# A change to a kernel

A Trainium2 kernel in raw Bass. Each change is traced through the code before it is run; then its result is given, and at the end why.

## The inputs

From the reference program:

~~~python
D_MODEL = 1024
BATCH = 1
SEQ = 256
DEPTH = 2
CHUNK = 64
Q_BLOCK = 128
NORM_EPS = 1e-6
MAX_STREAM_OFFSET = 4096
GDN_HEADS = 8
GDN_DK = 128
GDN_DV = 128
CONV_WIDTH = 4
GDN_QKV = 2 * GDN_HEADS * GDN_DK + GDN_HEADS * GDN_DV
GDN_Z = GDN_HEADS * GDN_DV
MLA_HEADS = 8
MLA_Q_LORA = 384
MLA_KV_LORA = 256
MLA_NOPE = 128
MLA_ROPE = 64
MLA_V = 128
MLA_QK_DIM = MLA_NOPE + MLA_ROPE
ROPE_BASE = 10000.0
D_FF = 4 * D_MODEL
N_BRANCHES = 2
PROJ_SIZES = (GDN_QKV, GDN_Z, GDN_HEADS, GDN_HEADS, MLA_Q_LORA, MLA_KV_LORA, MLA_ROPE, N_BRANCHES * D_MODEL)
PROJ_WIDTH = GDN_QKV + GDN_Z + 2 * GDN_HEADS + MLA_Q_LORA + MLA_KV_LORA + MLA_ROPE + N_BRANCHES * D_MODEL
kernel_name = "hybrid_gdn_mla_sandwich_trunk"
~~~

The reference program's inputs, by name, type and shape:

~~~text
x: float32 [1, 256, 1024]
positions: int32 [1, 256]
w_in: float32 [2, 1024, 6864]
conv_w: float32 [2, 4, 3072]
A_log: float32 [2, 8]
dt_bias: float32 [2, 8]
gdn_norm_w: float32 [2, 128]
q_a_norm_w: float32 [2, 384]
w_uq: float32 [2, 384, 1536]
kv_a_norm_w: float32 [2, 256]
w_ukv: float32 [2, 256, 2048]
w_branch_a: float32 [2, 1024, 1024]
w_branch_b: float32 [2, 1024, 1024]
w_out: float32 [2, 1024, 1024]
pre_mix_norm_w: float32 [2, 1024]
post_mix_norm_w: float32 [2, 1024]
pre_ffn_norm_w: float32 [2, 1024]
post_ffn_norm_w: float32 [2, 1024]
w_ff1: float32 [2, 1024, 4096]
w_ff2: float32 [2, 4096, 1024]
~~~

## The kernel

This version passes the check below. Parts that the changes do not touch are left out, as marked.

~~~python
from contextlib import ExitStack
import math
import numpy as np
import concourse.bass as bass
from concourse import mybir
F32 = mybir.dt.float32
F32R = mybir.dt.float32r
I32 = mybir.dt.int32
ALU = mybir.AluOpType
ACT = mybir.ActivationFunctionType
AX = mybir.AxisListType.X
P = 128
DEPTH, D, S = 2, 1024, 256
KD = D // P
NT = S // P
H, DK = 8, 128
ROPE, QL, KVL = 64, 384, 256
KQ, KKV = QL // P, KVL // P
EPS = 1e-6
CHUNK = 64
QKV = 3 * H * DK
FF = 4 * D
KF = FF // P
PIECE = 1024
PI_BELOW = 3.1415925
RING = 4
QUAD = 32
PAIRS = [0, 2, 1, 3]
KK_BANK = [0, 1, 2, 0]
# ... lines 30 to 32 left out
PRE_MIX, POST_MIX, PRE_FFN, POST_FFN, CONV = 0, KD, 2 * KD, 3 * KD, 4 * KD
QA = CONV + 4 * (QKV // P)
KVA = QA + KQ
# ... lines 36 to 42 left out
def jobs_of_a_layer():
    jobs, n = [], 0
    for kind, numbers, pieces in (("lat", range(3), 2), ("k", range(1), 2), ("z", range(1), 2), ("k", range(1, 4), 2),
                                  ("z", range(1, 4), 2), ("v", range(2), 2), ("gate", range(1), 2), ("v", range(2, 4), 2),
# ... lines 47 to 53 stand in the diff
    return jobs, int(n)
# ... lines 55 to 63 stand in the diff
    if n < 0:
        return n + 1
    return sum(len([q for q in p if q <= n]) for _, _, p in JOBS)
# ... lines 67 to 73 stand in the diff
    def job(kind, i, after=None):
        o.append(("job", JOB[kind, i]))
        flush()
        if after:
            late.append((after, i))
# ... lines 79 to 130 left out
    for n, (kind, part, i) in enumerate(between):
# ... lines 132 to 174 left out
    o += [("pv", 5), ("lnexp", 2)]
    for i in range(4):
        job("ya", i)
# ... lines 178 to 188 stand in the diff
            o.append(("squares", 1))
        if i == 1:
            o.append(("norm", 1))
# ... lines 192 to 202 stand in the diff
def build(nc, x_in, pos_in, w_in, prm_in, cst_in, out):
    with ExitStack() as ctx:
# ... lines 205 to 209 left out
        def keep(name, shape, dtype=F32):
            t = at(name, shape, dtype, base[0])
            base[0] += (size(shape) + 31) // 32 * 32
            return t
        def psum(name):
            return ctx.enter_context(nc.psum_tensor(name, [P, 512], F32))
        xT = keep("xT", [P, KD, S])
        raw = [keep(f"raw{i}", [P, PIECE]) for i in range(RING)]
        whi = [keep(f"whi{i}", [P, PIECE], F32R) for i in range(RING)]
        wlo = [keep(f"wlo{i}", [P, PIECE], F32R) for i in range(RING)]
# ... lines 220 to 223 left out
        sq = [keep(f"sq{i}", [P, 512]) for i in range(2)]
        rn = [keep(f"rn{i}", [P, 512]) for i in range(2)]
        xm = keep("xm", [P, S])
        sm = keep("sm", [P, 14, 32])
        gcT = keep("gcT", [QUAD + 8, S], F32R)
# ... lines 229 to 234 stand in the diff
        KIB = 1024
        def ph(name, shape, kib, dtype=F32):
            assert R0 + kib * KIB + size(shape) <= nc.sbuf_usable_end, name
            return at(name, shape, dtype, R0 + int(kib * KIB))
        uh = ph("uh", [P, KD, S], 0, F32R)
        ul = ph("ul", [P, KD, S], 8, F32R)
# ... lines 241 to 247 left out
        DT = ph("DT", [P, 4, 4, P], 76)
        LT = ph("LT", [P, 4, 4, P], 60)
# ... lines 250 to 274 left out
        qd = ph("qd", [P, H, P], 128)
# ... lines 276 to 281 left out
        oh = ph("oh", [P, H, S], 91, F32R)
        ol = ph("ol", [P, H, S], 32, F32R)
# ... lines 284 to 286 left out
        ah = ph("ah", [P, H, S], 68, F32R)
        al = ph("al", [P, H, S], 76, F32R)
        hA = ph("hA", [P, KD, S], 16)
        hB = [ph(f"hB{i}", [P, 512], 24 + 2 * i) for i in range(2)]
        hh = ph("hh", [P, KD, S], 99, F32R)
# ... lines 292 to 298 stand in the diff
        fr = [ph(f"fr{i}", [P, 512], 80 + 2 * i) for i in range(4)]
        pos_i = ph("pos_i", [P, S], 40, I32)
        ang = ph("ang", [P, 5, S], 41)
        dense = [psum(f"dense{i}") for i in range(3)]
        sides = ctx.enter_context(nc.psum_tensor("sides", [P, 5, 512], F32))
        side = [sides[:, i, :] for i in range(5)]
        k_squares = [sq[0], sq[1], rn[0], rn[1]]
        ident = cst[:, C_ID:C_ID + P]
# ... lines 307 to 310 left out
        ones = cst[:, C_ONE:C_ONE + P]
        perm = cst[:, C_PERM:C_PERM + P]
        amask = cst[:, C_AM:C_AM + S]
        def over_heads(ap, n):
            return ap.rearrange("p (a w) -> p a w", a=1).broadcast_to([P, n, ap.shape[1]])
# ... lines 316 to 321 left out
        def broadcast_gates(half, t):
            return sides[:, 2 * half:2 * half + 2, :].rearrange("p b (e t c) -> p b e t c", e=2, t=NT)[:, :, :, t, :]
        def beta_places(ap):
# ... lines 325 to 330 stand in the diff
        s_tab, s_prm, s_in, s_out = S_("s_tab"), S_("s_prm"), S_("s_in"), S_("s_out")
        s_x = [S_(f"s_x{c}") for c in range(4)]
        s_sel, s_bias, s_trig, s_trig_a, s_sin = S_("s_sel"), S_("s_bias"), S_("s_trig"), S_("s_trig_a"), S_("s_sin")
        hi_ready, lo_ready, steps_done = S_("hi_ready"), S_("lo_ready"), S_("steps_done")
        act_evac, dve_evac = S_("act_evac"), S_("dve_evac")
        rises_per_layer = {}
        def signal(name, rises):
            s = S_(name)
            rises_per_layer[s.name] = rises
            return s
# ... lines 341 to 347 stand in the diff
        ab_ex, ab_w, ab_ln, ab_rc = (signal("ab_ex", 1), signal("ab_w", 2), signal("ab_ln", 1), signal("ab_rc", 1))
        ab_sp, ab_a, ab_g, gc_mm = (signal("ab_sp", 3), signal("ab_a", 2), signal("ab_g", 1), signal("gc_mm", 1))
        gc_copied, gc_exp, conv_mid, silu_done = (signal("gc_copied", 4), signal("gc_exp", 2), signal("conv_mid", 72), signal("silu_done", 12))
# ... lines 351 to 370 left out
        on_mm, on_r, on_o, on_z = (signal("on_mm", 4), signal("on_r", 8), signal("on_o", 4), signal("on_z", 4))
        on_hi, on_lo, qr_mm, qr_b = (signal("on_hi", 4), signal("on_lo", 4), signal("qr_mm", 2), signal("qr_b", 4))
        qr_out, sc_mm, sm_mask, sm_max = (signal("qr_out", 2), signal("sc_mm", 6), signal("sm_mask", 6), signal("sm_max", 6))
# ... lines 374 to 385 stand in the diff
            return (0, range(4 * n, 4 * n + 4)) if n < 2 else (1, range(2 * (n - 2), 2 * (n - 2) + 2))
        def conv_place(n):
# ... lines 388 to 392 left out
        def piece_width(n):
            kind = next(k for k, _, p in JOBS if n in p)
# ... lines 395 to 404 stand in the diff
            for what, n in ORDER:
                goal = max(seen, splits_wanted(l, what, n))
                splits_at.append(range(seen, goal))
# ... lines 408 to 412 left out
        def _(sp):
            def x_part(c):
                sp.dma_start(xT[:, 2 * c:2 * c + 2, :], x_in[:, 2 * c:2 * c + 2, :]).then_inc(s_x[c], 16)
            x_part(0)
            for n in range(DEPTH * NPIECE):
                sp.wait_ge(lo_ready, n + 1)
                sp.dma_start(raw[n % RING][:], w_in[n]).then_inc(loaded[n % RING], 16)
                if n == 0:
                    for c in range(1, 4):
# ... lines 422 to 429 stand in the diff
        def _(pe):
# ... lines 431 to 438 stand in the diff
                        pe.wait_ge(dve_evac, l * NDVE_EVAC + n)
            def piece(l, n):
                pe.wait_ge(lo_ready, l * NPIECE + n + 1 + RING)
                return whi[n % RING], wlo[n % RING]
            def chunk_products(bank, n, k0, kcount, cols, ahi, alo, first, last, total_k, need=None):
                h_, l_ = whi[n % RING], wlo[n % RING]
                nch = cols // P
                for k in range(kcount):
                    if need is not None:
                        need(k0 + k)
                    for c in range(nch):
                        ws = slice(k * cols + c * P, k * cols + (c + 1) * P)
                        o_ = bank[:, c * S:(c + 1) * S]
                        is_first = first and k == 0 and c == 0
                        is_last = last and k == kcount - 1 and c == nch - 1
                        mm(o_, h_[:, ws], ahi[:, k0 + k, :], start=is_first, stop=False, skip_group_check=True)
                        mm(o_, h_[:, ws], alo[:, k0 + k, :], start=False, stop=False, skip_group_check=True)
                        x_ = mm(o_, l_[:, ws], ahi[:, k0 + k, :], start=False, stop=is_last, skip_group_check=True)
                return x_
            def half(l, j):
                def need(k):
                    if j == JOB["k", 0] and k % 2 == 0:
                        pe.wait_ge(u_lo, due(l, u_lo, k // 2 + 1))
# ... lines 462 to 471 stand in the diff
                if kind in ("v", "q", "k", "z", "gate", "lat"):
                    a_, b_ = (xh, xl) if kind == "lat" else (uh, ul)
                    def need(k):
# ... lines 475 to 478 left out
                    for h_, n in enumerate(pieces):
                        if begun and h_ == 0:
                            continue
# ... lines 482 to 496 stand in the diff
                        r.then_inc(steps_done, 1)
                elif kind == "uq":
                    n = pieces[0]
# ... lines 500 to 503 left out
                    r.then_inc(steps_done, 1)
# ... lines 505 to 517 left out
                elif kind == "vt":
# ... lines 519 to 521 left out
                    for k in range(KKV):
                        a_, b_ = lath[:, k, t * P:(t + 1) * P], latl[:, k, t * P:(t + 1) * P]
                        ws = slice(k * 512, (k + 1) * 512)
# ... lines 525 to 527 left out
                    r.then_inc(steps_done, 1)
                elif kind == "ff1":
                    def need1(k):
                        if i == 0:
                            pe.wait_ge(fu_lo, due(l, fu_lo, k + 1))
                    for h_, n in enumerate(pieces):
# ... lines 534 to 546 stand in the diff
                for c in (0, 1, 4, 5) if w else (0, 1):
# ... lines 548 to 784 left out
            def pv(l, n):
# ... lines 786 to 791 left out
                for e, h in enumerate(hs):
                    o_ = side[3 + n % 2][:, e * P:(e + 1) * P]
                    for kt in range(qt + 1):
# ... lines 795 to 812 stand in the diff
                        do[what](l, n)
        @block.scalar
        def _(act):
            A = nc.scalar.activation
            def copy(o_, i_):
                return A(o_, i_, ACT.Copy)
            def split_hi(n):
                s = n % RING
                w = piece_width(n % NPIECE)
                act.wait_ge(loaded[s], (n // RING + 1) * 16)
                act.wait_ge(steps_done, n // NPIECE * NSTEP + steps_through(n % NPIECE - RING) + RING)
                copy(whi[s][:, 0:w], raw[s][:, 0:w]).then_inc(hi_ready, 1)
            def rsqrt(l, rises, n, out_, in_, scale, bias_exp, bias_ln=eps_col):
# ... lines 826 to 841 stand in the diff
                      scale=prm_all[:, l, PRE_MIX + e:PRE_MIX + e + 1]).then_inc(x_hi, 1)
# ... lines 843 to 849 stand in the diff
                    sq_(l, n)
            def norm(l, w):
# ... lines 852 to 855 left out
                A(rn[1][:, 0:S], side[0][:, 0:S], ACT.Ln, scale=1.0 / D, bias=eps_col).then_inc(rnorm, 1)
                act.wait_ge(rnorm, due(l, rnorm, 1))
                A(xm[:], rn[1][:, 0:S], ACT.Exp, bias=lneps_col).then_inc(x_mean, 1)
                A(rn[1][:, 0:S], rn[1][:, 0:S], ACT.Exp, scale=-0.5).then_inc(rnorm, 1)
                for c in range(4):
                    pair = slice(2 * c, 2 * c + 2)
                    act.wait_ge(pre_scaled, due(l, pre_scaled, c + 1))
                    copy(uh[:, pair, :], utmp[:, pair, :]).then_inc(u_hi, 1)
# ... lines 864 to 872 stand in the diff
                if part == 0:
                    act.wait_ge(ab_z, due(l, ab_z, 2))
                    A(sm[:, 1, :], sm[:, 0, :], ACT.Abs).then_inc(ab_abs, 1)
                    act.wait_ge(ab_abs, due(l, ab_abs, 1))
                    A(sm[:, 2, :], sm[:, 1, :], ACT.Exp, scale=-1.0).then_inc(ab_ex, 1)
                elif part == 1:
                    act.wait_ge(ab_w, due(l, ab_w, 1))
                    A(sm[:, 4, :], sm[:, 3, :], ACT.Ln).then_inc(ab_ln, 1)
                else:
                    act.wait_ge(ab_sp, due(l, ab_sp, 3))
                    A(sm[:, 8, :].rearrange("p (t n) -> p t n", t=NT)[:, :, 8:16],
# ... lines 884 to 892 stand in the diff
                    n = 4 * "kvq".index(kind) + i
                    dst, chunk0 = conv_place(n)
                    for c in range(2):
                        x_ = A(dst[:, 2 * (n % 4) + c, :], bank[:, c * S:(c + 1) * S], ACT.Identity,
                               scale=prm_all[:, l, CONV + 3 * (QKV // P) + chunk0 + c:CONV + 3 * (QKV // P) + chunk0 + c + 1])
                    x_.then_inc(tap0, 1)
                    if n >= 2:
                        act.wait_ge(conv_mid, due(l, conv_mid, 6 * (n - 1)))
                    copy(cb[n % 2][:], bank[:]).then_inc(act_evac, 1)
                elif kind == "lat":
                    if i < 2:
                        A(sq_kv[:] if i == 0 else sq_q[:, 0:512], bank[:], ACT.Square).then_inc(lat_sq, 1)
                    else:
                        A(sq_q[:, 512:768], bank[:, 0:S], ACT.Square).then_inc(lat_sq, 1)
                elif kind == "uq":
                    dst = qn[:, pair, :] if i < 4 else qr[:, 2 * (i - 4):2 * (i - 4) + 2, :]
                    copy(dst, bank[:]).then_inc(act_evac, 1)
                elif kind == "kn":
                    copy(kn[:, pair, :], bank[:]).then_inc(act_evac, 1)
                elif kind == "gate":
                    c = slice(2 * (i % 4), 2 * (i % 4) + 2)
                    A(gates[:, i // 4, c, :] if i else gate0[:], bank[:], ACT.Tanh, scale=0.5).then_inc(act_evac, 1)
                elif kind == "vt":
                    h0 = 4 * (i // 2)
                    if i == 0:
                        act.wait_ge(kr_out, due(l, kr_out, 2))
# ... lines 919 to 929 stand in the diff
                A(dst, dst, ACT.Silu).then_inc(silu_done, 1)
            def zsilu(l, i):
                z_ = zs[:, 2 * i:2 * i + 2, :]
                act.wait_ge(act_evac, l * NACT_EVAC + evacs_through(JOB["z", i])[1])
                A(z_, z_, ACT.Silu).then_inc(z_silu, 1)
            def ksq(l, i):
                act.wait_ge(silu_done, due(l, silu_done, i + 1))
                A(k_squares[i][:], kT[:, 2 * i:2 * i + 2, :].rearrange("p c s -> p (c s)"), ACT.Square).then_inc(ks_sq, 1)
# ... lines 938 to 1041 left out
            def pv(l, n):
# ... lines 1043 to 1045 left out
                copy(ah[:, hs[0]:hs[0] + nh, qt * P:(qt + 1) * P], side[3 + n % 2][:, 0:nh * P]).then_inc(pv_hi, 1)
            def exptanh(l, _):
                nc.scalar.preload_act_table_set("exp_and_others")
            def hsplit(l, i):
# ... lines 1050 to 1063 stand in the diff
            act.dma_start(cst[:, C_FREQ:NCST], cst_in[:, C_FREQ:NCST]).then_inc(s_tab, 16)
            act.wait_ge(s_x[1], 16)
            act.dma_start(cst[:, 0:C_FREQ], cst_in[:, 0:C_FREQ]).then_inc(s_in, 16)
# ... lines 1067 to 1075 left out
        @block.vector
        def _(dve):
# ... lines 1078 to 1084 stand in the diff
                s = n % RING
                w = piece_width(n % NPIECE)
                dve.wait_ge(hi_ready, n + 1)
                TT(wlo[s][:, 0:w], raw[s][:, 0:w], f32(whi[s][:, 0:w]), ALU.subtract).then_inc(lo_ready, 1)
            def col(l, n):
                return prm_all[:, l, n:n + 1]
            def x_low(l, e):
                dve.wait_ge(x_hi, due(l, x_hi, e + 1))
                STT(xl[:, e, :], xT[:, e, :], col(l, PRE_MIX + e), f32(xh[:, e, :]), ALU.mult, ALU.subtract).then_inc(x_lo, 1)
# ... lines 1094 to 1108 left out
                def low(c):
                    pair = slice(2 * c, 2 * c + 2)
                    dve.wait_ge(u_hi, due(l, u_hi, c + 1))
                    TT(ul[:, pair, :], utmp[:, pair, :], f32(uh[:, pair, :]), ALU.subtract).then_inc(u_lo, 1)
# ... lines 1113 to 1289 left out
            def sc(l, n):
# ... lines 1291 to 1307 left out
                TT(e_, e_, along(rs[:, 0:nh], w), ALU.mult).then_inc(sm_out, 1)
            def pv(l, n):
# ... lines 1310 to 1312 left out
                where = (slice(None), slice(hs[0], hs[0] + nh), slice(qt * P, (qt + 1) * P))
                TT(al[where], side[3 + n % 2][:, 0:nh * P].rearrange("p (e c) -> p e c", e=nh), f32(ah[where]),
# ... lines 1315 to 1323 stand in the diff
                if kind == "ya":
                    dve.wait_ge(act_evac, l * NACT_EVAC + evacs_through(JOB["gate", i])[1])
                    STT(hA[:, pair, :], gates[:, 0, pair, :] if i else gate0[:], 1.0, b2, ALU.add, ALU.mult).then_inc(dve_evac, 1)
                elif kind == "lat":
                    dve.wait_ge(lat_sq, due(l, lat_sq, i + 1))
                    for c in range(2 if i < 2 else 1):
                        x_ = TS(latT[:, 2 * i + c, :], bank[:, c * S:(c + 1) * S], col(l, KVA + c if i == 0 else QA + 2 * i - 2 + c),
                                None, ALU.mult)
# ... lines 1332 to 1344 stand in the diff
                    STT(hB[i % 2][:].rearrange("p (c s) -> p c s", c=2), gates[:, 1, pair, :], 1.0, b2, ALU.add,
                        ALU.mult).then_inc(dve_evac, 1)
                    dve.wait_ge(dve_evac, l * NDVE_EVAC + evacs_through(j)[1])
                    TT(hA[:, pair, :], hA[:, pair, :], hB[i % 2][:].rearrange("p (c s) -> p c s", c=2),
                       ALU.add).then_inc(h_sum, 1)
                elif kind == "ff1":
                    if i == 0:
                        dve.wait_ge(rnorm, due(l, rnorm, 4))
                    STT(fr[i % 4][:].rearrange("p (c s) -> p c s", c=2), b2, 0.0, over_heads(rn[1][:, 0:S], 2), ALU.max,
                        ALU.mult).then_inc(dve_evac, 1)
            def hsplit(l, i):
# ... lines 1356 to 1399 stand in the diff
            V.memset(lneps_col, math.log(EPS)).then_inc(s_bias, 1)
            dve.wait_ge(s_prm, 16)
# ... lines 1402 to 1408 left out
        def _(pool):
            G = nc.gpsimd.tensor_tensor
            def qd_(l, half):
# ... lines 1412 to 1414 left out
                G(qd[:, hs, :], qT[:, hs, P:2 * P], qd[:, hs, :], ALU.mult).then_inc(qd_out, 1)
            def sign(l, _):
                if l == 0:
                    pool.wait_ge(s_trig_a, 2)
                    nc.gpsimd.tensor_scalar(sinT[:], sinT[:], cst[:, C_FREQ + 1:C_FREQ + 2], None, ALU.mult).then_inc(s_sin, 1)
            def squares(l, _):
# ... lines 1421 to 1431 stand in the diff
                nc.gpsimd.memset(W64[0:QUAD, :, :, QUAD:2 * QUAD], 0.0).then_inc(w_zeroed, 1)
                for b in range(1, 4):
# ... lines 1434 to 1437 left out
                    pool.sem_inc(zero_turn, 1)
                    nc.gpsimd.memset(XT[QUAD * b:QUAD * (b + 1), :, :, 0:QUAD * b], 0.0).then_inc(xt_zeroed, 1)
                pool.wait_ge(xt_zeroed, due(l, xt_zeroed, 3))
            def osq(l, i):
                pair = slice(2 * i, 2 * i + 2)
                pool.wait_ge(o_sq, due(l, o_sq, i + 1))
                pool.wait_ge(q_sq, due(l, q_sq, i + 1))
                G(sq[i % 2][:], sq[i % 2][:], q2[:, pair, :].rearrange("p c s -> p (c s)"), ALU.add).then_inc(on_sq, 1)
            def osplit(l, i):
                o_ = oT[:, 2 * i:2 * i + 2, :].rearrange("p c s -> p (c s)")
                pool.wait_ge(on_o, due(l, on_o, i + 1))
                pool.wait_ge(z_silu, due(l, z_silu, 4))
                G(o_, o_, zs[:, 2 * i:2 * i + 2, :].rearrange("p c s -> p (c s)"), ALU.mult).then_inc(on_z, 1)
# ... lines 1451 to 1462 stand in the diff
                n_[0] += 1
# ... lines 1464 to 1467 left out
            t2 = round((turn - t1) * 2 ** 22) / 2 ** 22
# ... lines 1469 to 1475 stand in the diff
            for dst, shift, add in ((0, 0.25, 0.5 * math.pi), (1, 0.0, 0.0)):
                step(GS(A_(3), A_(2), 1.0 / turn, shift, ALU.mult, ALU.add))
# ... lines 1478 to 1514 left out
def blocks(w, k0, kn_, cols):
    a = w[k0 * P:(k0 + kn_) * P][:, cols]
    return a.reshape(kn_, P, -1).transpose(1, 0, 2).reshape(P, -1)
def lay_out_weights(w_in, w_uq, w_ukv, w_a, w_b, w_out, w_ff1, w_ff2):
# ... lines 1519 to 1524 left out
    pieces = []
    per_head = DK + ROPE
    for lyr in range(DEPTH):
        def wide(w, cols, kd=KD):
            for h_ in range(kd // 4):
                pieces.append(blocks(w, 4 * h_, 4, cols))
        krope = kr0 + r(ROPE)
        last = np.concatenate([w_in[lyr][:, np.concatenate([cq0 + 256 + r(128), krope, z0 + H * DK + r(2 * H)])],
                               np.zeros((D, 48), np.float32)], axis=1)
        for kind, i, _ in JOBS:
# ... lines 1535 to 1545 left out
            elif kind == "uq":
                if i < 4:
                    cols = np.concatenate([(2 * i + e) * per_head + r(DK) for e in range(2)])
                else:
# ... lines 1550 to 1559 stand in the diff
    for lyr in range(DEPTH):
        cols = [p[n][lyr].reshape(-1, P).T for n in ("pre_mix_norm_w", "post_mix_norm_w", "pre_ffn_norm_w", "post_ffn_norm_w")]
# ... lines 1562 to 1564 left out
        out.append(np.concatenate(cols, axis=1))
# ... lines 1566 to 1585 left out
~~~

## The check

Each version is built for the chip and then run in the instruction-level simulator with its race detector on. The run must end, and the outputs must be finite and agree with the reference within bounds. A version can fail by a data race, a semaphore race, a deadlock, NaN or inf, wrong values, a read of memory that it has not written, or a refusal by the build. The simulator fills memory that was never written with NaN and refuses most reads of bytes that still belong to an earlier tile.

## Change 1, to the kernel above

~~~diff
--- before.py
+++ after.py
@@ -47,7 +47,7 @@
                                   ("q", range(4), 2),
                                   ("kn", range(4), 0.5), ("vt", range(4), 0.5), ("uq", (4, 5, 0, 1, 2, 3), 1),
                                   ("gate", range(1, 8), 2), ("ya", range(4), 2), ("yb", range(4), 2),
-                                  ("out", range(4), 2), ("ff1", range(16), 2), ("ff2", range(4), 8)):
+                                  ("out", range(2), 4), ("ff1", range(16), 2), ("ff2", range(2), 16)):
         for i in numbers:
             jobs.append((kind, i, list(range(int(n), max(int(n) + 1, int(n + pieces))))))
             n += pieces
@@ -55,9 +55,13 @@
 JOBS, NPIECE = jobs_of_a_layer()
 JOB = {(kind, i): j for j, (kind, i, _) in enumerate(JOBS)}
 EVAC_BY_ACT = {"v", "q", "k", "uq", "kn", "vt", "z", "gate"}
+BY_TOKEN = {"out", "ff2"}
+HELD = 2
 NJOB = len(JOBS)
 NACT_EVAC = sum(k in EVAC_BY_ACT for k, _, _ in JOBS)
-NDVE_EVAC = NJOB - NACT_EVAC
+NDVE_EVAC = sum(k not in EVAC_BY_ACT and k not in BY_TOKEN for k, _, _ in JOBS)
+BY_FEATURE = [j for j, (k, _, _) in enumerate(JOBS) if k not in BY_TOKEN]
+BANK = {j: n % 3 for n, j in enumerate(BY_FEATURE)}
 def steps_through(n, job=False):
     if job:
         return sum(len(p) for _, _, p in JOBS[:n + 1])
@@ -67,7 +71,7 @@
 NSTEP = steps_through(NJOB - 1, job=True)
 def evacs_through(j):
     mine = JOBS[j][0] in EVAC_BY_ACT
-    return mine, sum((k in EVAC_BY_ACT) == mine for k, _, _ in JOBS[:j + 1])
+    return mine, sum((k in EVAC_BY_ACT) == mine for k, _, _ in JOBS[:j + 1] if k not in BY_TOKEN)
 def schedule():
     o = [("xsplit", 0), ("xsplit", 1), ("sq", 0), ("sq", 1), ("sqsum", 0), ("sq", 2), ("sq", 3), ("sqsum", 1)]
     late = []
@@ -178,11 +182,10 @@
     for i in range(4):
         job("yb", i, "hsplit")
     flush()
-    for i in range(4):
-        job("out", i)
-        if i in (1, 2):
-            o.append(("yadd", i - 1))
-    o += [("ysum", 0), ("post", 0), ("fsplit_x", 0)]
+    job("out", 0)
+    o.append(("ysq", 0))
+    job("out", 1)
+    o += [("post", 0), ("fsplit_x", 0), ("ahead", 0)]
     for i in range(16):
         o.append(("job", JOB["ff1", i]))
         if i == 0:
@@ -192,11 +195,10 @@
         flush()
         late.append(("fsplit", i))
     flush()
-    for i in range(4):
-        job("ff2", i)
-        if i in (1, 2):
-            o.append(("yadd", 1 + i))
-    o += [("ysum", 1), ("post", 1)]
+    job("ff2", 0)
+    o.append(("ysq", 1))
+    job("ff2", 1)
+    o.append(("post", 1))
     return o
 ORDER = schedule()
 assert [n for what, n in ORDER if what == "job"] == list(range(NJOB))
@@ -229,6 +231,7 @@
         sel = keep("sel", [P, 8], F32R)
         mx = keep("mx", [P, 4])
         rs = keep("rs", [P, 4])
+        yss = keep("yss", [P, 8])
         bias_cols = keep("bias_cols", [P, 3])
         eps_col, qeps_col, lneps_col = bias_cols[:, 0:1], bias_cols[:, 1:2], bias_cols[:, 2:3]
         R0 = (base[0] + 127) // 128 * 128 + 64
@@ -292,7 +295,7 @@
         hl = ph("hl", [P, KD, S], 111, F32R)
         fuh = ph("fuh", [P, KD, S], 0, F32R)
         ful = ph("ful", [P, KD, S], 8, F32R)
-        yT = ph("yT", [P, KD, S], 120)
+        yr = ph("yr", [P, NT, D], 120)
         fusq = ph("fusq", [P, KD, S], 24)
         fh = ph("fh", [P, KF, S], 16, F32R)
         fl = ph("fl", [P, KF, S], 48, F32R)
@@ -325,6 +328,10 @@
             return ap.rearrange("p (t n) -> p t n", t=NT)[:, :, 8:16]
         def half_places(ap, half):
             return ap.rearrange("p (t n) -> p t n", t=NT)[:, :, 8 + 4 * half:12 + 4 * half]
+        def y_bank(f, t):
+            return side[2 * f + t]
+        def turn_bank(w, c):
+            return [side[4], dense[2 if w else (BANK[JOB["ff1", 0]] + 2) % 3], side[0], side[2]][c]
         def S_(name):
             return ctx.enter_context(nc.semaphore(name))
         loaded = [S_(f"loaded{i}") for i in range(RING)]
@@ -341,7 +348,7 @@
         fu_hi, fu_lo = (signal("fu_hi", 8), signal("fu_lo", 8))
         x_hi, x_lo = (signal("x_hi", 8), signal("x_lo", 8))
         sq_sum_dve, sq_sum_pool = (signal("sq_sum_dve", 3), signal("sq_sum_pool", 2))
-        x_by_pool, x_by_dve, y_add = (signal("x_by_pool", 4), signal("x_by_dve", 4), signal("y_add", 4))
+        x_new = signal("x_new", 16)
         squared, sumsq, rnorm, x_mean = (signal("squared", 8), signal("sumsq", 2), signal("rnorm", 4), signal("x_mean", 1))
         pre_scaled, u_hi, u_lo = (signal("pre_scaled", 4), signal("u_hi", 4), signal("u_lo", 4))
         ab_mm, ab_z, ab_abs = (signal("ab_mm", 1), signal("ab_z", 2), signal("ab_abs", 1))
@@ -374,12 +381,15 @@
         sm_sub, sm_exp, sm_sum, sm_rec = (signal("sm_sub", 6), signal("sm_exp", 6), signal("sm_sum", 6), signal("sm_rec", 6))
         sm_out, tr_mm, tr_out, pv_mm = (signal("sm_out", 6), signal("tr_mm", 6), signal("tr_out", 6), signal("pv_mm", 6))
         pv_hi, pv_lo, h_sum = (signal("pv_hi", 6), signal("pv_lo", 6), signal("h_sum", 4))
-        h_hi, h_lo, y_sq, y_mm = (signal("h_hi", 4), signal("h_lo", 4), signal("y_sq", 8), signal("y_mm", 2))
-        y_r, y_scaled, f_sq = (signal("y_r", 4), signal("y_scaled", 8), signal("f_sq", 16))
+        h_hi, h_lo, y_mm, y_ss = (signal("h_hi", 4), signal("h_lo", 4), signal("y_mm", 6), signal("y_ss", 8))
+        y_mean, y_r, y_by_act, y_by_dve = (signal("y_mean", 2), signal("y_r", 8), signal("y_by_act", 10), signal("y_by_dve", 2))
+        y_turned, f_sq = (signal("y_turned", 8), signal("f_sq", 16))
         f_hi, f_lo = (signal("f_hi", 16), signal("f_lo", 16))
         block = ctx.enter_context(nc.Block())
         def due(l, s, n):
             return l * rises_per_layer[s.name] + n
+        def x_made(l, w, e):
+            return (2 * l + w - 1) * KD + e + 1
         def products_done(l, j):
             return l * NSTEP + steps_through(j, job=True) + RING
         def unit(n):
@@ -395,10 +405,12 @@
             return KQ * 256 if kind == "uq" else PIECE
         def splits_wanted(l, what, n):
             if what == "job":
-                ahead = 2 if n == NJOB - 1 else RING
+                ahead = RING - HELD if JOBS[n][:2] in (("out", 1), ("ff2", 1)) else RING
                 return min(l * NPIECE + JOBS[n][2][-1] + ahead, DEPTH * NPIECE)
             if what == "half":
                 return l * NPIECE + JOBS[n][2][0] + RING
+            if what == "ahead":
+                return l * NPIECE + JOBS[JOB["out", 1]][2][-1] + RING
             return l * NPIECE + {("xsplit", 1): 1 + l, ("sq", 0): 2 + l, ("sqsum", 1): 3 + l}.get((what, n), 0)
         splits_at, seen = [], 0
         for l in range(DEPTH):
@@ -422,8 +434,7 @@
                         x_part(c)
             for c in range(4):
                 pair = slice(2 * c, 2 * c + 2)
-                x_pair = x_by_pool if c % 2 else x_by_dve
-                sp.wait_ge(x_pair, due(DEPTH, x_pair, 1 + c // 2))
+                sp.wait_ge(x_new, x_made(DEPTH, 0, 2 * c + 1))
                 sp.dma_start(out[:, pair, :], xT[:, pair, :]).then_inc(s_out, 16)
             sp.wait_ge(s_out, 4 * 16)
         @block.tensor
@@ -431,8 +442,9 @@
             mm = nc.tensor.matmul
             pe.sem_inc(steps_done, RING)
             def banks_free(l, j):
-                if j >= 3:
-                    by_act, n = evacs_through(j - 3)
+                place = BY_FEATURE.index(j)
+                if place >= 3:
+                    by_act, n = evacs_through(BY_FEATURE[place - 3])
                     if by_act:
                         pe.wait_ge(act_evac, l * NACT_EVAC + n)
                     else:
@@ -462,10 +474,12 @@
                 banks_free(l, j)
                 n = JOBS[j][2][0]
                 piece(l, n)
-                chunk_products(dense[j % 3], n, 0, 4, 256, uh, ul, True, False, KD, need).then_inc(steps_done, 1)
+                chunk_products(dense[BANK[j]], n, 0, 4, 256, uh, ul, True, False, KD, need).then_inc(steps_done, 1)
             def job(l, j):
                 kind, i, pieces = JOBS[j]
-                bank = dense[j % 3]
+                if kind in BY_TOKEN:
+                    return by_token(l, kind, i, pieces)
+                bank = dense[BANK[j]]
                 begun = ("half", j) in ORDER
                 if not begun:
                     banks_free(l, j)
@@ -482,15 +496,13 @@
                         piece(l, n)
                         r = chunk_products(bank, n, 4 * h_, 4, 256, a_, b_, h_ == 0, h_ == 1, KD, need)
                         r.then_inc(steps_done, 1)
-                elif kind in ("ya", "yb", "out"):
-                    a_, b_ = {"ya": (oh, ol), "yb": (ah, al), "out": (hh, hl)}[kind]
+                elif kind in ("ya", "yb"):
+                    a_, b_ = {"ya": (oh, ol), "yb": (ah, al)}[kind]
                     if kind == "yb" and i == 0:
                         pe.wait_ge(pv_lo, due(l, pv_lo, 6))
                     def need(k):
                         if kind == "ya" and i == 0:
                             pe.wait_ge(on_lo, due(l, on_lo, k // 2 + 1))
-                        if kind == "out" and i == 0:
-                            pe.wait_ge(h_lo, due(l, h_lo, k // 2 + 1))
                     for h_, n in enumerate(pieces):
                         piece(l, n)
                         r = chunk_products(bank, n, 4 * h_, 4, 256, a_, b_, h_ == 0, h_ == 1, KD, need)
@@ -534,13 +546,40 @@
                         piece(l, n)
                         r = chunk_products(bank, n, 4 * h_, 4, 256, fuh, ful, h_ == 0, h_ == 1, KD, need1)
                         r.then_inc(steps_done, 1)
-                elif kind == "ff2":
-                    for h_, n in enumerate(pieces):
-                        piece(l, n)
-                        if i == 0:
-                            pe.wait_ge(f_lo, due(l, f_lo, 2 * h_ + 2))
-                        r = chunk_products(bank, n, 4 * h_, 4, 256, fh, fl, h_ == 0, h_ == 7, KF)
-                        r.then_inc(steps_done, 1)
+            def by_token(l, kind, f, pieces):
+                w = kind == "ff2"
+                a_, b_, low_ready = (fh, fl, f_lo) if w else (hh, hl, h_lo)
+                def token_products(p, n, t):
+                    bank = y_bank(f, t)
+                    for e in range(2):
+                        k = 2 * p + e
+                        ws = slice(e * 512, (e + 1) * 512)
+                        ts_ = slice(t * P, (t + 1) * P)
+                        last = k == 2 * len(pieces) - 1
+                        mm(bank[:], a_[:, k, ts_], whi[n % RING][:, ws], start=(k == 0), stop=False)
+                        mm(bank[:], a_[:, k, ts_], wlo[n % RING][:, ws], start=False, stop=False)
+                        r = mm(bank[:], b_[:, k, ts_], whi[n % RING][:, ws], start=False, stop=last)
+                    return r
+                held = HELD if f else 0
+                for p, n in enumerate(pieces[:len(pieces) - held]):
+                    piece(l, n)
+                    if f == 0:
+                        pe.wait_ge(low_ready, due(l, low_ready, p + 1))
+                    token_products(p, n, 0)
+                    r = token_products(p, n, 1)
+                    r.then_inc(steps_done, 1)
+                if f == 0:
+                    pe.wait_ge(steps_done, l * NSTEP + steps_through(JOB[kind, 0], job=True) + RING)
+                    pe.sem_inc(y_mm, 1)
+                    return
+                late = list(enumerate(pieces))[len(pieces) - held:]
+                for p, n in late:
+                    piece(l, n)
+                    r = token_products(p, n, 0)
+                r.then_inc(y_mm, 1)
+                for p, n in late:
+                    r = token_products(p, n, 1)
+                    r.then_inc(steps_done, 1)
             def norm(l, w):
                 q_ = fusq if w else usq
                 pe.wait_ge(s_in, 16)
@@ -795,18 +834,23 @@
                         p_ = PT[n % 2][:, (e * (qt + 1) + kt) * P:(e * (qt + 1) + kt + 1) * P]
                         r = mm(o_, vt[:, kt, h, :], p_, start=(kt == 0), stop=(kt == qt))
                 r.then_inc(pv_mm, 1)
-            def ysum(l, w):
-                pe.wait_ge(y_add, due(l, y_add, 2 * w + 2))
-                for n in range(2):
-                    if n:
-                        pe.wait_ge(y_sq, due(l, y_sq, 4 * w + 4))
-                    for e in range(2):
-                        r = mm(side[1][:, 0:S], ones, sq[n][:, e * S:(e + 1) * S], start=(n == 0 and e == 0),
-                               stop=(n == 1 and e == 1))
-                r.then_inc(y_mm, 1)
+            def post(l, w):
+                pe.wait_ge(s_in, 16)
+                for c in range(4):
+                    pe.wait_ge(y_by_act, due(l, y_by_act, 5 * w + 1 + c // 2))
+                    for e in (2 * c, 2 * c + 1):
+                        nc.tensor.transpose(turn_bank(w, c)[:, e % 2 * S:e % 2 * S + P], yr[:, 0, e * P:(e + 1) * P], ident)
+                for c in range(4):
+                    if c == 0:
+                        pe.wait_ge(y_by_dve, due(l, y_by_dve, w + 1))
+                    else:
+                        pe.wait_ge(y_by_act, due(l, y_by_act, 5 * w + 2 + c))
+                    for e in (2 * c, 2 * c + 1):
+                        r = nc.tensor.transpose(turn_bank(w, c)[:, e % 2 * S + P:e % 2 * S + 2 * P], yr[:, 1, e * P:(e + 1) * P], ident)
+                    r.then_inc(y_turned, 1)
             do = dict(norm=norm, logits=logits, dt=dt, job=job, gc=gc, vtrans=vtrans, ksum=ksum, latn=latn, kr=kr_, ktrans=ktrans, kk=kk, qk=qk,
                       lvP=lvP, lvV=lvV, pairP=pairP, pairV=pairV, lastP=lastP, lastV=lastV, half=half, t_v0=t_v0, t_st=t_st, t_ks=t_ks, t_v1=t_v1, t_o=t_o, onrm=onrm,
-                      sc=sc, tr=tr, pv=pv, ysum=ysum, qrope=qrope)
+                      sc=sc, tr=tr, pv=pv, post=post, qrope=qrope)
             for l in range(DEPTH):
                 for what, n in ORDER:
                     if what in do:
@@ -826,16 +870,14 @@
                 A(out_, in_, ACT.Ln, scale=scale, bias=bias_ln).then_inc(rises, 1)
                 act.wait_ge(rises, due(l, rises, 2 * n + 1))
                 A(out_, out_, ACT.Exp, scale=-0.5, bias=bias_exp).then_inc(rises, 1)
-            def x_there(l, w, c):
+            def x_there(l, w, e):
                 if l == 0 and w == 0:
-                    act.wait_ge(s_x[c], 16)
+                    act.wait_ge(s_x[e // 2], 16)
                 else:
-                    x_pair = x_by_pool if c % 2 else x_by_dve
-                    act.wait_ge(x_pair, due(l, x_pair, 1 + 2 * w + c // 2))
+                    act.wait_ge(x_new, x_made(l, w, e))
             def xsplit(l, part):
                 for e in (range(2), range(2, KD))[part]:
-                    if e % 2 == 0:
-                        x_there(l, 0, e // 2)
+                    x_there(l, 0, e)
                     if l == 0 and e == 0:
                         act.wait_ge(s_prm, 16)
                     A(xh[:, e, :], xT[:, e, :], ACT.Identity,
@@ -843,7 +885,7 @@
             def sq_(l, n):
                 w, c = divmod(n, 4)
                 pair = slice(2 * c, 2 * c + 2)
-                x_there(l, w, c)
+                x_there(l, w, 2 * c + 1)
                 A((fusq if w else usq)[:, pair, :], xT[:, pair, :], ACT.Square).then_inc(squared, 1)
             def squares(l, _):
                 for n in range(4, 8):
@@ -864,9 +906,7 @@
                 A(sm[:, 12, 0:H], prm_all[:, l, ALOG:ALOG + H], ACT.Exp).then_inc(ab_a, 1)
             def fsplit_x(l, _):
                 for c in range(KD):
-                    x_pair = x_by_pool if c // 2 % 2 else x_by_dve
-                    if c % 2 == 0:
-                        act.wait_ge(x_pair, due(l, x_pair, 3 + c // 4))
+                    x_there(l, 1, c)
                     A(fuh[:, c, :], xT[:, c, :], ACT.Identity,
                       scale=prm_all[:, l, PRE_FFN + c:PRE_FFN + c + 1]).then_inc(fu_hi, 1)
             def logits(l, part):
@@ -884,9 +924,9 @@
                       sm[:, 7, :].rearrange("p (t n) -> p t n", t=NT)[:, :, 8:16], ACT.Exp, scale=-1.0).then_inc(ab_a, 1)
             def job(l, j):
                 kind, i, _ = JOBS[j]
-                bank = dense[j % 3]
-                if kind not in EVAC_BY_ACT and kind not in ("lat", "out", "ff2"):
+                if kind not in EVAC_BY_ACT and kind != "lat":
                     return
+                bank = dense[BANK[j]]
                 act.wait_ge(steps_done, products_done(l, j))
                 pair = slice(2 * i, 2 * i + 2)
                 if kind in ("v", "q", "k"):
@@ -919,11 +959,12 @@
                     copy(vt[:, i % 2, h0:h0 + 4, :], bank[:]).then_inc(act_evac, 1)
                 elif kind == "z":
                     copy(zs[:, pair, :], bank[:]).then_inc(act_evac, 1)
-                elif kind in ("out", "ff2"):
-                    w = kind == "ff2"
-                    if i >= 2:
-                        act.wait_ge(y_add, due(l, y_add, 2 * w + i - 1))
-                    A(sq[min(i, 1)][:], bank[:], ACT.Square).then_inc(y_sq, 1)
+            def y_square(l, w, f, t):
+                A(sq[t][:], y_bank(f, t)[:], ACT.Square, accum_out=yss[:, 2 * f + t:2 * f + t + 1]).then_inc(y_ss, 1)
+            def ysq(l, w):
+                act.wait_ge(y_mm, due(l, y_mm, 3 * w + 1))
+                for t in range(NT):
+                    y_square(l, w, 0, t)
             def silu(l, n):
                 dst = conv_place(n)[0][:, 2 * (n % 4):2 * (n % 4) + 2, :]
                 act.wait_ge(conv_mid, due(l, conv_mid, 6 * (n + 1)))
@@ -1050,14 +1091,32 @@
                 act.wait_ge(h_sum, due(l, h_sum, i + 1))
                 A(hh[:, 2 * i:2 * i + 2, :], hA[:, 2 * i:2 * i + 2, :], ACT.Copy, scale=0.5).then_inc(h_hi, 1)
             def post(l, w):
-                act.wait_ge(y_mm, due(l, y_mm, w + 1))
-                rsqrt(l, y_r, w, rn[0][:, 0:S], side[1][:, 0:S], 1.0 / D, 0.0)
+                def scaled(t, a_, b_):
+                    f = a_ // 512
+                    A(yr[:, t, a_:b_], y_bank(f, t)[:, a_ - 512 * f:b_ - 512 * f], ACT.Identity,
+                      scale=yss[:, 4 + t:5 + t]).then_inc(y_by_act, 1)
+                for t in range(NT):
+                    if t == 0:
+                        act.wait_ge(y_mm, due(l, y_mm, 3 * w + 2))
+                    else:
+                        act.wait_ge(steps_done, products_done(l, JOB["ff2" if w else "out", 1]))
+                    y_square(l, w, 1, t)
+                    act.wait_ge(y_ss, due(l, y_ss, 4 * w + 3 + t))
+                    act.wait_ge(y_mean, due(l, y_mean, w + 1))
+                    rsqrt(l, y_r, 2 * w + t, yss[:, 4 + t:5 + t], yss[:, 2 + t:3 + t], 1.0 / D, 0.0, yss[:, 6 + t:7 + t])
+                    act.wait_ge(y_r, due(l, y_r, 4 * w + 2 * t + 2))
+                    if t == 0:
+                        scaled(0, 0, 512)
+                        scaled(0, 512, 1024)
+                    else:
+                        for c in range(1, 4):
+                            scaled(1, 256 * c, 256 * (c + 1))
             def fsplit(l, i):
                 act.wait_ge(f_sq, due(l, f_sq, i + 1))
                 copy(fh[:, 2 * i:2 * i + 2, :], fr[i % 4][:]).then_inc(f_hi, 1)
             do = dict(xsplit=xsplit, trig=trig, sq=sq_, squares=squares, norm=norm, fsplit_x=fsplit_x, logits=logits, job=job, silu=silu, ksq=ksq, ksr=ksr, q2=q2_, osq=osq, lnexp=lnexp, latn=latn, latm=lat_scale,
                       dexp=dexp, eg=eg, zsilu=zsilu, x1=x1, pairP=pairP, pairV=pairV, lastP=lastP, lastV=lastV, t_st=t_st, t_o=t_o, onrm=onrm, osplit=osplit, sc=sc, tr=tr, pv=pv, exptanh=exptanh,
-                      hsplit=hsplit, post=post, fsplit=fsplit)
+                      hsplit=hsplit, ysq=ysq, post=post, fsplit=fsplit)
             nc.scalar.preload_act_table_set("natural_log_exp_and_others")
             act.dma_start(prm_all[:], prm_in).then_inc(s_prm, 16)
             act.dma_start(pos_i[:], pos_in).then_inc(s_tab, 16)
@@ -1078,7 +1137,6 @@
             V = nc.vector
             TT, TS, STT = V.tensor_tensor, V.tensor_scalar, V.scalar_tensor_tensor
             dve.sem_inc(lo_ready, RING)
-            dve.sem_inc(x_by_dve, 2)
             def f32(ap):
                 return ap.bitcast(F32)
             def split_lo(n):
@@ -1315,9 +1373,9 @@
                    ALU.subtract).then_inc(pv_lo, 1)
             def job(l, j):
                 kind, i, _ = JOBS[j]
-                bank = dense[j % 3]
-                if kind in EVAC_BY_ACT:
+                if kind in EVAC_BY_ACT or kind in BY_TOKEN:
                     return
+                bank = dense[BANK[j]]
                 dve.wait_ge(steps_done, products_done(l, j))
                 pair = slice(2 * (i % 4), 2 * (i % 4) + 2)
                 b2 = bank[:].rearrange("p (c s) -> p c s", c=2)
@@ -1332,13 +1390,6 @@
                     if i == 2:
                         dve.wait_ge(rnorm, due(l, rnorm, 2))
                         x_ = TT(krx[0:80, :], bank[0:80, S:2 * S], rn[1][0:80, 0:S], ALU.mult)
-                    x_.then_inc(dve_evac, 1)
-                elif kind in ("out", "ff2"):
-                    w = kind == "ff2"
-                    dve.wait_ge(y_sq, due(l, y_sq, 4 * w + i + 1))
-                    for c in range(2):
-                        x_ = TS(yT[:, 2 * i + c, :], bank[:, c * S:(c + 1) * S], col(l, (POST_FFN if w else POST_MIX) + 2 * i + c),
-                                None, ALU.mult)
                     x_.then_inc(dve_evac, 1)
                 elif kind == "yb":
                     dve.wait_ge(act_evac, l * NACT_EVAC + evacs_through(JOB["gate", 4 + i])[1])
@@ -1356,44 +1407,35 @@
                 p_ = slice(2 * i, 2 * i + 2)
                 dve.wait_ge(h_hi, due(l, h_hi, i + 1))
                 STT(hl[:, p_, :], hA[:, p_, :], 0.5, f32(hh[:, p_, :]), ALU.mult, ALU.subtract).then_inc(h_lo, 1)
+            def ysq(l, w):
+                dve.wait_ge(y_ss, due(l, y_ss, 4 * w + 2))
+                TS(yss[:, 6:8], yss[:, 0:2], 1.0 / D, EPS, ALU.mult, ALU.add).then_inc(y_mean, 1)
             def post(l, w):
-                dve.wait_ge(y_r, due(l, y_r, 2 * w + 2))
-                dve.wait_ge(dve_evac, l * NDVE_EVAC + evacs_through(JOB["ff2" if w else "out", 3])[1])
-                def times_norm(c):
-                    pair = slice(2 * c, 2 * c + 2)
-                    TT(yT[:, pair, :], yT[:, pair, :], over_heads(rn[0][:, 0:S], 2), ALU.mult).then_inc(y_scaled, 1)
-                def add(c):
-                    dve.wait_ge(y_scaled, due(l, y_scaled, 4 * w + c + 1))
-                    pair = slice(2 * c, 2 * c + 2)
-                    TT(xT[:, pair, :], xT[:, pair, :], yT[:, pair, :], ALU.add).then_inc(x_by_dve, 1)
-                def low(c):
+                def add(e):
+                    dve.wait_ge(y_turned, due(l, y_turned, 4 * w + e // 2 + 1))
+                    STT(xT[:, e, :], turn_bank(w, e // 2)[:, e % 2 * S:(e % 2 + 1) * S], col(l, (POST_FFN if w else POST_MIX) + e),
+                        xT[:, e, :], ALU.mult, ALU.add).then_inc(x_new, 1)
+                def low(e):
                     if w == 0:
-                        x_pair = x_by_pool if c % 2 else x_by_dve
-                        dve.wait_ge(x_pair, due(l, x_pair, 3 + c // 2))
-                        for e in (2 * c, 2 * c + 1):
-                            dve.wait_ge(fu_hi, due(l, fu_hi, e + 1))
-                            STT(ful[:, e, :], xT[:, e, :], col(l, PRE_FFN + e), f32(fuh[:, e, :]), ALU.mult,
-                                ALU.subtract).then_inc(fu_lo, 1)
+                        dve.wait_ge(fu_hi, due(l, fu_hi, e + 1))
+                        STT(ful[:, e, :], xT[:, e, :], col(l, PRE_FFN + e), f32(fuh[:, e, :]), ALU.mult,
+                            ALU.subtract).then_inc(fu_lo, 1)
                     elif l + 1 < DEPTH:
-                        for e in (2 * c, 2 * c + 1):
-                            x_low(l + 1, e)
-                times_norm(0)
+                        x_low(l + 1, e)
+                dve.wait_ge(y_r, due(l, y_r, 4 * w + 4))
+                TS(yr[:, 1, 0:256], y_bank(0, 1)[:, 0:256], yss[:, 5:6], None, ALU.mult).then_inc(y_by_dve, 1)
                 add(0)
-                times_norm(1)
-                low(0)
-                times_norm(2)
-                add(2)
-                low(1)
-                times_norm(3)
-                low(2)
-                low(3)
+                for e in range(KD):
+                    if e + 1 < KD:
+                        add(e + 1)
+                    low(e)
             def fsplit(l, i):
                 dve.wait_ge(f_hi, due(l, f_hi, i + 1))
                 TT(fl[:, 2 * i:2 * i + 2, :], fr[i % 4][:].rearrange("p (c s) -> p c s", c=2),
                    f32(fh[:, 2 * i:2 * i + 2, :]), ALU.subtract).then_inc(f_lo, 1)
             do = dict(xsplit=xsplit, sqsum=sqsum, norm=norm, logits=logits, gc=gc, dt=dt, ksc=ksc, vtrans=vtrans, conv=conv, latn=latn, latm=lat_scale, latl=lat_low, kr=kr_, qrope=qrope, ktrans=ktrans,
                       kk=kk, qk=qk, x1=x1, lvP=lvP, lvV=lvV, t_v0=t_v0, t_v1=t_v1, t_ks=t_ks, onrm=onrm, osplit=osplit, sc=sc, pv=pv, job=job,
-                      hsplit=hsplit, post=post, fsplit=fsplit)
+                      hsplit=hsplit, ysq=ysq, post=post, fsplit=fsplit)
             V.memset(f32(gcT[:]), 0.0).then_inc(s_sel, 1)
             V.memset(eps_col, EPS).then_inc(s_bias, 1)
             V.memset(qeps_col, EPS * EPS * DK).then_inc(s_bias, 1)
@@ -1421,11 +1463,6 @@
                 for c in (0, 4):
                     pool.wait_ge(squared, due(l, squared, 4 + c // 2 + 2))
                     G(fusq[:, c:c + 2, :], fusq[:, c:c + 2, :], fusq[:, c + 2:c + 4, :], ALU.add).then_inc(sq_sum_pool, 1)
-            def yadd(l, n):
-                pool.wait_ge(y_sq, due(l, y_sq, 4 * (n // 2) + n % 2 + 2))
-                if n % 2:
-                    pool.wait_ge(y_add, due(l, y_add, n))
-                G(sq[0][:], sq[0][:], sq[1][:], ALU.add).then_inc(y_add, 1)
             def zero(l, _):
                 pool.wait_ge(kk_out, due(l, kk_out, 1))
                 pool.sem_inc(zero_turn, 1)
@@ -1451,12 +1488,7 @@
             def fsplit(l, i):
                 pool.wait_ge(dve_evac, l * NDVE_EVAC + evacs_through(JOB["ff1", i])[1])
                 G(fr[i % 4][:], fr[i % 4][:], fr[i % 4][:], ALU.mult).then_inc(f_sq, 1)
-            def post(l, w):
-                for c in (1, 3):
-                    pair = slice(2 * c, 2 * c + 2)
-                    pool.wait_ge(y_scaled, due(l, y_scaled, 4 * w + c + 1))
-                    G(xT[:, pair, :], xT[:, pair, :], yT[:, pair, :], ALU.add).then_inc(x_by_pool, 1)
-            do = dict(squares=squares, yadd=yadd, sign=sign, qd=qd_, zero=zero, osq=osq, osplit=osplit, fsplit=fsplit, post=post)
+            do = dict(squares=squares, sign=sign, qd=qd_, zero=zero, osq=osq, osplit=osplit, fsplit=fsplit)
             GS = nc.gpsimd.tensor_scalar
             n_ = [0]
             def step(ins):
@@ -1469,7 +1501,6 @@
             t3 = turn - t1 - t2
             magic = 1.5 * 2 ** 23
             A_ = lambda i: ang[:, i, :]
-            pool.sem_inc(x_by_pool, 2)
             pool.wait_ge(s_tab, 2 * 16)
             step(nc.gpsimd.tensor_copy(A_(2), pos_i[:]))
             step(GS(A_(2), A_(2), cst[:, C_FREQ:C_FREQ + 1], None, ALU.mult))
@@ -1550,10 +1581,11 @@
                     cols = np.concatenate([(4 * (i - 4) + e) * per_head + DK + r(ROPE) for e in range(4)])
                 p_ = blocks(w_uq[lyr], 0, KQ, cols)
                 pieces.append(np.pad(p_, ((0, 0), (0, PIECE - p_.shape[1]))))
-            elif kind == "ff2":
-                wide(w_ff2[lyr], 256 * i + r(256), KF)
+            elif kind in BY_TOKEN:
+                for p_ in range(KF // 2 if kind == "ff2" else KD // 2):
+                    pieces.append(blocks((w_ff2 if kind == "ff2" else w_out)[lyr], 2 * p_, 2, 512 * i + r(512)))
             else:
-                wide({"ya": w_a, "yb": w_b, "out": w_out, "ff1": w_ff1}[kind][lyr], 256 * i + r(256))
+                wide({"ya": w_a, "yb": w_b, "ff1": w_ff1}[kind][lyr], 256 * i + r(256))
     return np.ascontiguousarray(np.stack(pieces))
 def lay_out_params(p):
     out = []
~~~

### Trace

1. Hunks in order.
- Job list: `out` and `ff2` become 2 jobs of 4 and 16 pieces.
- `BY_TOKEN`, `HELD`, `BY_FEATURE`, `BANK`; `NDVE_EVAC` and `evacs_through` skip by-token jobs.
- `schedule`: `yadd`, `ysum` go; `ysq`, `ahead` come.
- Buffers: `yss` [P,8] added, `yT` becomes `yr` [P,2,1024]; `y_bank` (side 0 to 3), `turn_bank` (side 4, a dense bank, side 0, side 2).
- Semaphores: `x_new` 16 replaces `x_by_pool`, `x_by_dve`, `y_add`; `y_mm` 6, `y_ss` 8, `y_mean` 2, `y_r` 8, `y_by_act` 10, `y_by_dve` 2, `y_turned` 8.
- `x_made`, `splits_wanted`, output DMA waits.
- PE: `banks_free`, `by_token`, `post`; `ysum` removed.
- ACT: `x_there`, `y_square`, `ysq`, `post`. DVE: `ysq`, `post`. Pool: `yadd`, `post` removed.
- Weights: `out`/`ff2` laid out as two k-blocks by 512 columns.

2. Weight steps. `out`: 2 x 4 = 8 pieces, formerly 4 x 2 = 8. `ff2`: 2 x 16 = 32, formerly 4 x 8 = 32. Each piece is 2 blocks of 512 = 1024 columns, and `token_products` takes `e * 512`; k = 2p+e runs 0..7 or 0..31. `steps_done` rises once per piece: for f=1 two (or 14) early, two late. `NPIECE` and `NSTEP` hold.

3. PSUM for products. f=0 writes side 0 and 1, f=1 side 2 and 3, each a full bank with one `start` at k=0. Could side 3 still be read by `pv`? `yb` waits `pv_lo` 6, whose DVE instruction reads side 3 or 4 after ACT's `pv_hi`, so those reads are over for both banks.

4. Turn banks. c=2 writes side 0 and c=3 writes side 2 after `y_by_act` 5w+2, which is both `scaled(0, ...)` calls; these are the last readers of side 0 and side 2. For w=0 the dense bank is that of the job just before `ff1` 0, namely `yb` 3; its evacuation leads to `h_sum`, `h_hi`, `h_lo`, for which `out` 0 waits. `ff1` 2 reuses the bank without its own wait on the DVE adds, but `ff1` 0 waits for `fu_lo` up to 8, and `low(7)` follows every `add`. The accesses are ordered.

5. Scalars. `y_ss`: two in `ysq`, two in `post`, per w: 8 per layer. `y_mean` 1 per w: 2. `rsqrt` with n = 2w+t gives 2 rises each: 8. `y_by_act`: 2+3 per w: 10. `y_by_dve` 2, `y_turned` 4 per w: 8, `x_new` 8 per w: 16. Each agrees with its declared count. `yss[:, 6:8]` is written by DVE before the `Ln` reads it, through `y_mean`.

6. `y_mm` is declared 6, and the waits use stride 3: ACT `ysq` waits `due(l, y_mm, 3 * w + 1)`, ACT `post` waits `due(l, y_mm, 3 * w + 2)`. Which lines raise it? In `by_token` with f=0: `pe.sem_inc(y_mm, 1)`, one, then return. With f=1: `r.then_inc(y_mm, 1)`. Is that one inside the loop over `late`, which would give two rises? It stands at the indentation of `for p, n in late:`, after the loop, so it attaches to the last product only: one. The second late loop raises `steps_done` alone. So a w gives 2 rises, a layer 4.

7. Could an omitted line give the third? In the earlier version `y_mm` was declared 2 per layer and `ysum` raised it twice, for w=0 and w=1; `ysum` is deleted. An unseen raise would have made that version's count disagree. PE's new `post` raises only `y_turned`. No third rise exists.

8. Layer 0 by hand. `out` 0: value 1; ACT `ysq(0)` waits 1, passes. `out` 1: value 2; ACT `post(0)` waits 2, passes. `ff2` 0: value 3; ACT `ysq(1)` waits 0*6 + 3 + 1 = 4. It does not pass.

9. Can `ff2` 1 bring 4? It raises `y_mm` only after its last two pieces. Its 16 pieces need `lo_ready`, which follows `hi_ready` from ACT's `split_hi`. The goal at job `ff2` 0 is its last piece + RING, exclusive, so at most 3 pieces of `ff2` 1 are split by then; the goal for `ff2` 1 is a later entry of `ORDER`, after `ysq`. Where splits sit inside an entry is in an omitted line. If they follow entry order, ACT is stopped in `ysq(1)`, PE stops in `piece` for the fourth piece, and neither moves.

10. Without resting on that omitted line: suppose every piece were split. `ff2` 1 then brings 4, `ysq(1)` passes, and ACT `post(1)` waits 5. PE has nothing left in the layer that raises `y_mm`. PE `post(1)` waits `y_by_act` 5*1+1 = 6, with only 5 raised by w=0, and ACT `post` is what raises it. ACT waits on PE and PE on ACT. The cycle holds either way.

11. Remaining places. Splits around the held pieces: at `out` 1 the goal is last+2 exclusive, so the highest is last+1, in the slot of last-3, whose `steps_done` comes before the held part; the `ahead` entry comes after `post`. No earlier stop for w=0. `STT` in DVE `post` takes one PSUM and one SBUF tensor; the Trainium skill's PSUM page allows at most one tensor input from PSUM, so the operand is legal. PE transposes take fp32 `yr` and `ident` after `s_in`. `yr` is 2 x 1024 x 4 = 8 KiB, as `yT` was; `yss` adds a few bytes, so space barely grows.

12. Same-engine order. `y_square` in `post` rewrites `sq[t]`, which only ACT touches there and nobody reads; ACT first waits for `y_mm`, which PE raises behind a piece that ACT split after `ysq`. `x_low(l + 1, e)` follows `add(e + 1)` and waits `x_hi`, which ACT raises after `x_new`.

13. Weighing. The sums, banks and layouts trace clean through the first `post`. The certain fault is `y_mm`: two rises per w against a stride of 3, so in layer 0 the `ff2` part waits for values 4 and 5 that PE cannot deliver in time or at all. No race or bad value was found ahead of it. The forecast is that the run stops with ACT and PE waiting on each other.

Verdict before the run: it deadlocks (chance of passing: 3 in 100).

### Result

The version failed with a data race.

~~~text
PsumBankConflict: PSUM bank conflict (core 0): Activation READ(sides) and the earlier DVE READ(sides) both use PSUM bank 4, partitions 0-31, and nothing orders them: the earlier instruction is DVE instruction #364 and engine Activation is only synchronized with DVE instructions through #362.
Prior Instruction I-12251 : DVE TensorScalarPtr wait:S[y_r]>=4 out=[dt.float32@yr_138_set+1024:[[2048, 128], [1, 256]]] in=[dt.float32@sides_set+512:[[2560, 128], [1, 256]], dt.float32@yss_76_set+5:[[8, 128], [1, 1]]] op0=AluOpType.mult reverse0=False op1=AluOpType.bypass reverse1=False apply_transpose=False is_tensor_scalar_addr=False is_scalar_tensor_tensor=False is_tensor_tensor_scan=False negate_second_output=False  update:S[y_by_dve]++1
Current Instruction I-10316 : ACT Activation wait:S[y_r]>=4 out=[dt.float32@yr_138_set+1280:[[2048, 128], [1, 256]]] in=[dt.float32@sides_set+768:[[2560, 128], [1, 256]], 0, dt.float32@yss_76_set+5:[[8, 128], [1, 1]], 0] func=ActivationFunctionType.Identity  update:S[y_by_act]++1
~~~

## Trying a fix

The message names PSUM bank 4. With `dense` in banks 0 to 2, that is `side[1]`, or `y_bank(0, 1)`. DVE #364 is the `TS` in `post` on columns 0 to 255; Activation's `scaled(1, 256, 512)` reads columns 256 to 511. Both wait only for `y_r` 4, and Activation knows DVE through #362. The change splits this bank between engines without ordering them; the Trainium skill's PSUM page counts two reads of one bank and quadrant as a collision. Activation has to wait for `y_by_dve`, which that `TS` already raises; columns 512 onward lie in `side[3]`. Behind this stands the fault of steps 6 to 10: `y_mm` rises twice per `w`, so the count must be 4 and the stride 2.

~~~diff
--- before.py
+++ after.py
@@ -382,5 +382,5 @@
         sm_out, tr_mm, tr_out, pv_mm = (signal("sm_out", 6), signal("tr_mm", 6), signal("tr_out", 6), signal("pv_mm", 6))
         pv_hi, pv_lo, h_sum = (signal("pv_hi", 6), signal("pv_lo", 6), signal("h_sum", 4))
-        h_hi, h_lo, y_mm, y_ss = (signal("h_hi", 4), signal("h_lo", 4), signal("y_mm", 6), signal("y_ss", 8))
+        h_hi, h_lo, y_mm, y_ss = (signal("h_hi", 4), signal("h_lo", 4), signal("y_mm", 4), signal("y_ss", 8))
         y_mean, y_r, y_by_act, y_by_dve = (signal("y_mean", 2), signal("y_r", 8), signal("y_by_act", 10), signal("y_by_dve", 2))
         y_turned, f_sq = (signal("y_turned", 8), signal("f_sq", 16))
@@ -963,5 +963,5 @@
                 A(sq[t][:], y_bank(f, t)[:], ACT.Square, accum_out=yss[:, 2 * f + t:2 * f + t + 1]).then_inc(y_ss, 1)
             def ysq(l, w):
-                act.wait_ge(y_mm, due(l, y_mm, 3 * w + 1))
+                act.wait_ge(y_mm, due(l, y_mm, 2 * w + 1))
                 for t in range(NT):
                     y_square(l, w, 0, t)
@@ -1098,5 +1098,5 @@
                 for t in range(NT):
                     if t == 0:
-                        act.wait_ge(y_mm, due(l, y_mm, 3 * w + 2))
+                        act.wait_ge(y_mm, due(l, y_mm, 2 * w + 2))
                     else:
                         act.wait_ge(steps_done, products_done(l, JOB["ff2" if w else "out", 1]))
@@ -1110,4 +1110,5 @@
                         scaled(0, 512, 1024)
                     else:
+                        act.wait_ge(y_by_dve, due(l, y_by_dve, w + 1))
                         for c in range(1, 4):
                             scaled(1, 256 * c, 256 * (c + 1))
~~~

In `post`, Activation now reads `side[1]` only after DVE's read has completed. The new wait cannot close a cycle: DVE's `TS` needs `y_r` 4, raised before it. `y_by_dve` rises once per `w`, so `w + 1` fits. `y_mm` now reaches 1 to 4 in layer 0 and 5 to 8 in layer 1, as waited. The remaining risk is a fault in the second `post` or across the layer boundary, where the first run never came; the printed waits there look complete. Chance of passing: 80 in 100.

The patched version passed the check.

The run confirms the two mends together; neither was run alone, and the patched version was not run on a chip. The new wait cures the conflict and gives up the overlap of the two `side[1]` reads; the `side[3]` slices queue behind it too. "the count must be 4" is too strong: a third rise of `y_mm` per `w` would also fit. Nor is Activation the one that "has to wait": DVE could follow it instead.

## Why change 1 failed

The PSUM rule named in the fix decides it: two engines may not access one bank and 32-partition quadrant at once, reads against reads included. A chip is harmed when the reads overlap: `PSUM_COLLISION` and mostly wrong read data. Before the change, DVE waited for `y_sq` from ACT's `Square` before reading the same dense bank. For `y_mm`: a wait above the rises made so far never passes if later rises depend on it.

The trace in hindsight. No step compared DVE's read of `y_bank(0, 1)` with the first trip of ACT's `for c in range(1, 4)`. Step 5 counted "2+3 per w" for `y_by_act` without expanding the three trips into banks. Step 4 treated only the turn banks, and step 11, among the PSUM reads, checked only the legality of the `STT` operand. Step 13's "No race or bad value was found" therefore rested on an unmade comparison. Its claim that the banks "trace clean through the first `post`" is false, and its forecast that this run would stop in a deadlock was wrong.

The `y_mm` finding of steps 6 to 10 recounts correctly. It bites only at `ff2` in layer 0, after `post(0)` has met the bank conflict, so the stall itself never showed in a run. The patched version does not have it: it declares 4 and waits `2 * w + 1` and `2 * w + 2`.

To carry over. When a change lets two engines access PSUM, as when it splits the evacuation of a bank between ScalarE and VectorE, expand each access to its bank and quadrant. Check that any two accesses by different engines to one bank and quadrant are ordered, reads against reads and disjoint columns included. A deadlock found later in the program does not excuse skipping the banks met before it.
